# A change to a kernel

A Trainium2 kernel in Tile for eight cores. Each change is traced through the code before it is run; then its result is given, and at the end why.

## The inputs

From the reference program:

~~~python
D_MODEL = 1024
BATCH = 1
SEQ = 256
DEPTH = 2
DEC_BATCH = 1
DEC_SEQ = 512
PAST_LEN = 128
N_MIXERS = 2
D_FF = 2816
FFN_RESIDUAL_WEIGHT = 0.5
CONV_WIDTH = 31
CONV_HALF = CONV_WIDTH // 2
N_HEADS = 8
QK_NOPE_DIM = 128
QK_ROPE_DIM = 64
V_HEAD_DIM = 128
Q_LORA_RANK = 384
KV_LORA_RANK = 256
ROPE_THETA = 10000.0
Q_BLOCK = 128
NORM_EPS = 1e-6
kernel_name = 'hybrid_conformer_mla_encoder'
~~~

The reference program's inputs, by name, type and shape, before any split over the cores:

~~~text
x_prompt: bfloat16 [1, 256, 1024]
x_sample: bfloat16 [1, 512, 1024]
l0_ffn1_pre_g: bfloat16 [1024]
l0_ffn1_w_gate: bfloat16 [1024, 2816]
l0_ffn1_w_up: bfloat16 [1024, 2816]
l0_ffn1_w_down: bfloat16 [2816, 1024]
l0_ffn1_post_g: bfloat16 [1024]
l0_mix_pre_g: bfloat16 [1024]
l0_conv_w_pw1: bfloat16 [1024, 2048]
l0_conv_b_pw1: bfloat16 [2048]
l0_conv_w_dw: bfloat16 [31, 1024]
l0_conv_b_dw: bfloat16 [1024]
l0_conv_ln_g: bfloat16 [1024]
l0_conv_ln_b: bfloat16 [1024]
l0_conv_w_pw2: bfloat16 [1024, 1024]
l0_conv_b_pw2: bfloat16 [1024]
l0_mix_post_g: bfloat16 [1024]
l0_ffn2_pre_g: bfloat16 [1024]
l0_ffn2_w_gate: bfloat16 [1024, 2816]
l0_ffn2_w_up: bfloat16 [1024, 2816]
l0_ffn2_w_down: bfloat16 [2816, 1024]
l0_ffn2_post_g: bfloat16 [1024]
l1_ffn1_pre_g: bfloat16 [1024]
l1_ffn1_w_gate: bfloat16 [1024, 2816]
l1_ffn1_w_up: bfloat16 [1024, 2816]
l1_ffn1_w_down: bfloat16 [2816, 1024]
l1_ffn1_post_g: bfloat16 [1024]
l1_mix_pre_g: bfloat16 [1024]
l1_mla_w_dq: bfloat16 [1024, 384]
l1_mla_q_norm_g: bfloat16 [384]
l1_mla_w_uq: bfloat16 [384, 1536]
l1_mla_w_dkv: bfloat16 [1024, 320]
l1_mla_kv_norm_g: bfloat16 [256]
l1_mla_w_uk: bfloat16 [256, 1024]
l1_mla_w_uv: bfloat16 [256, 1024]
l1_mla_w_o: bfloat16 [1024, 1024]
l1_mix_post_g: bfloat16 [1024]
l1_ffn2_pre_g: bfloat16 [1024]
l1_ffn2_w_gate: bfloat16 [1024, 2816]
l1_ffn2_w_up: bfloat16 [1024, 2816]
l1_ffn2_w_down: bfloat16 [2816, 1024]
l1_ffn2_post_g: bfloat16 [1024]
~~~

## The kernel

This version passes the check below.

~~~python
import ml_dtypes
import numpy as np
import concourse.bass as bass
from concourse import mybir
BF = mybir.dt.bfloat16
F16 = mybir.dt.float16
F32 = mybir.dt.float32
I32 = mybir.dt.int32
ALU = mybir.AluOpType
ACTF = mybir.ActivationFunctionType
AX = mybir.AxisListType
MANUAL = {mybir.EngineType.PE, mybir.EngineType.Pool}
GROUPS = [list(range(8))]
C8 = ("core_a", "core_b", "hbm")
EPS = 1e-6
HS = 1.0 / 16.0
def input_shard_spec():
    spec = {}
    for p in ("l0_ffn1", "l0_ffn2", "l1_ffn1", "l1_ffn2"):
        spec[p + "_w_gate"] = (None, C8)
        spec[p + "_w_up"] = (None, C8)
        spec[p + "_w_down"] = (C8, None)
    spec["l0_conv_w_dw"] = (None, C8)
    spec["l0_conv_b_dw"] = (C8,)
    spec["l1_mla_w_uq"] = (None, C8)
    spec["l1_mla_w_uk"] = (None, C8)
    spec["l1_mla_w_uv"] = (None, C8)
    return spec
def _tables():
    t = {}
    t["ident"] = np.eye(128).astype(ml_dtypes.bfloat16)
    rot = np.zeros((128, 128), np.float32)
    for i in range(64):
        for a in (0, 64):
            for b in (0, 64):
                rot[a + i, b + i] = 1.0
    t["dup"] = rot
    rev = np.zeros((31, 31), np.float32)
    rev[np.arange(31), 30 - np.arange(31)] = 1.0
    t["rev"] = rev.astype(ml_dtypes.bfloat16)
    zz = np.zeros((128, 8, 240), np.float32)
    for g in range(8):
        for c in range(16):
            zz[g * 16 + c, g, 112 + c] = 1.0
    t["zz"] = zz.reshape(128, 8 * 240).astype(ml_dtypes.bfloat16)
    mk = np.zeros((128, 16), np.float32)
    mk[np.arange(128), np.arange(128) % 16] = 0.5
    t["mask"] = mk
    inv = 10000.0 ** (-np.arange(0, 64, 2, dtype=np.float32) / 64)
    pos = np.arange(512, dtype=np.float32)
    ang = pos[None, :] * inv.astype(np.float32)[:, None]
    cos, sin = np.cos(ang), np.sin(ang)
    tab = np.concatenate([cos, cos, sin, sin], 0).astype(np.float32)
    for nm, n in (("p", 32), ("s", 64)):
        tt = tab[:, : 8 * n].reshape(128, n, 8).transpose(0, 2, 1)
        tq = tab[:, : 8 * n].reshape(128, n // 32, 32, 8).transpose(0, 1, 3, 2)
        t["ropeq_" + nm] = np.ascontiguousarray(tq).reshape(128, 8 * n)
        t["ropek_" + nm] = np.ascontiguousarray(tt.transpose(1, 0, 2))
    return t
def kernel(tc, ins, outs):
    nc = tc.nc
    V, S, T, G = nc.vector, nc.scalar, nc.tensor, nc.gpsimd
    tabs = {k: nc.inline_tensor(v, name="tab_" + k) for k, v in _tables().items()}
    from contextlib import ExitStack
    with ExitStack() as es:
        cp = es.enter_context(tc.sbuf_pool(name="const", bufs=1))
        wk = es.enter_context(tc.sbuf_pool(name="work", bufs=2))
        pp = es.enter_context(tc.psum_pool(name="psum", bufs=1))
        def ps(shape, tag, bufs):
            return pp.tile(shape, F32, name=tag, tag=tag, bufs=bufs)
        def ps_gu(shape): return ps(shape, "gu", 3)
        def ps_y(shape): return ps(shape, "yy", 2)
        def ps_red(shape): return ps(shape, "red", 2)
        def ps_st(shape): return ps(shape, "st", 1)
        def ffnw_tile(nm):
            return cp.tile([128, 8704], BF, name=nm, tag="ffnw", bufs=2)
        xin = ffnw_tile("xin")[:, 0:6144].rearrange("p (t d) -> p t d", t=6)
        xs_src = ins["x_sample"][:, :, :].rearrange("o (t p) d -> p (o t) d", p=128)
        vec0 = cp.tile([8, 128], BF, name="vec0")
        ident = cp.tile([128, 128], BF, name="ident")
        nc.sync.dma_start(out=xin[:, 0:2, :], in_=xs_src[:, 0:2, :])
        nc.scalar.dma_start(out=vec0[:], in_=ins["l0_ffn1_pre_g"][:].rearrange("(m p) -> m p", p=128))
        nc.scalar.dma_start(out=ident[:], in_=tabs["ident"][:, :])
        nc.sync.dma_start(out=xin[:, 2:4, :], in_=xs_src[:, 2:4, :])
        vec1 = cp.tile([96, 128], BF, name="vec1")
        vec2 = cp.tile([64, 128], BF, name="vec2")
        col = {}
        def vload(tile, row, nm, rows):
            nc.sync.dma_start(out=tile[row:row + rows, :], in_=ins[nm][:].rearrange("(m p) -> m p", p=128))
        W = {}
        pend = []
        def ld(out, in_, key):
            pend.append((out, in_, key))
        DEP = mybir.DependencyInfo(mybir.DependencyClass.Sync, mybir.DependencyReason.DATA)
        def release(k, trig):
            for _ in range(k):
                if pend:
                    i = nc.sync.dma_start(out=pend[0][0], in_=pend[0][1])
                    del pend[0]
                    if trig is not None:
                        tc.add_manual_dep(i.ins, trig.ins.name, DEP, reason="dma turn")
        last_trig = [None]
        def need(key):
            ix = [i for i, e in enumerate(pend) if e[2] == key]
            if ix:
                release(ix[-1] + 1, last_trig[0])
        def load_ffn(p):
            w = ffnw_tile(p + "w")
            wg = w[:, 0:2816].rearrange("p (k f) -> p k f", k=8)
            wu = w[:, 2816:5632].rearrange("p (k f) -> p k f", k=8)
            wd = w[:, 5632:8704].rearrange("p (k f) -> p k f", k=3)
            ld(wg, ins[p + "_w_gate"][:, :].rearrange("(k p) f -> p k f", p=128), p)
            ld(wu, ins[p + "_w_up"][:, :].rearrange("(k p) f -> p k f", p=128), p)
            d = ins[p + "_w_down"]
            ld(wd[:, 0:2, :], d[0:256, :].rearrange("(k p) f -> p k f", p=128), p)
            ld(wd[0:96, 2, :], d[256:352, :], p)
            W[p] = (wg, wu, wd)
        load_ffn("l0_ffn1")
        release(2, None)
        nc.sync.dma_start(out=xin[:, 4:6, :], in_=ins["x_prompt"][:, :, :].rearrange("o (t p) d -> p (o t) d", p=128))
        pid = nc.sync.partition_id()
        x_p = ins["x_prompt"][:, :, :].rearrange("o (u r) d -> r (o u) d", r=8)
        x_s = ins["x_sample"][:, :, :].rearrange("o (u r) d -> r (o u) d", r=8)
        xrow = cp.tile([96, 1024], BF, name="xrow")
        nc.sync.dma_start(out=xrow[0:32, :], in_=x_p[bass.ds(pid, 1), :, :].rearrange("o u d -> (o u) d"))
        nc.sync.dma_start(out=xrow[32:96, :], in_=x_s[bass.ds(pid, 1), :, :].rearrange("o u d -> (o u) d"))
        release(99, None)
        r1 = 0
        for nm, rows in (("l0_ffn1_pre_g", 8), ("l0_ffn1_post_g", 8), ("l0_mix_pre_g", 8), ("l0_conv_b_pw1", 16),
                         ("l0_conv_ln_g", 8), ("l0_conv_ln_b", 8), ("l0_conv_b_pw2", 8), ("l0_mix_post_g", 8),
                         ("l0_ffn2_pre_g", 8), ("l0_ffn2_post_g", 8)):
            vload(vec1, r1, nm, rows)
            col[nm] = (0, r1, rows)
            r1 += rows
        r2 = 0
        for nm, rows in (("l1_ffn1_pre_g", 8), ("l1_ffn1_post_g", 8), ("l1_mix_pre_g", 8), ("l1_mix_post_g", 8),
                         ("l1_ffn2_pre_g", 8), ("l1_ffn2_post_g", 8), ("l1_mla_q_norm_g", 3), ("l1_mla_kv_norm_g", 2)):
            vload(vec2, r2, nm, rows)
            col[nm] = (1, r2, rows)
            r2 += rows
        def wtile(nm, key, k, f, t):
            t = t.rearrange("p (k f) -> p k f", k=k)
            src = ins[key][:, :].rearrange("(k p) f -> p k f", p=128)
            step = max(1, 2048 // f)
            for i in range(0, k, step):
                ld(t[:, i:min(i + step, k), :], src[:, i:min(i + step, k), :], key)
            return t
        w_dw = cp.tile([31, 128], BF, name="w_dw")
        nc.sync.dma_start(out=w_dw[:], in_=ins["l0_conv_w_dw"][:, :])
        bdw8 = cp.tile([8, 16], BF, name="bdw8")
        nc.sync.dma_start(out=bdw8[:], in_=ins["l0_conv_b_dw"][:].rearrange("(g c) -> g c", c=16))
        rev = cp.tile([31, 31], BF, name="rev")
        nc.sync.dma_start(out=rev[:], in_=tabs["rev"][:, :])
        zz = cp.tile([128, 8, 240], BF, name="zz")
        nc.sync.dma_start(out=zz[:], in_=tabs["zz"][:, :].rearrange("p (g f) -> p g f", g=8))
        mask = cp.tile([128, 16], F32, name="mask")
        nc.sync.dma_start(out=mask[:], in_=tabs["mask"][:, :])
        dup = cp.tile([128, 128], F32, name="dup")
        nc.sync.dma_start(out=dup[:], in_=tabs["dup"][:, :])
        ropeq, ropek = {}, {}
        for nm, n in (("p", 32), ("s", 64)):
            ropeq[nm] = cp.tile([128, 8 * n], F32, name="ropeq" + nm)
            nc.sync.dma_start(out=ropeq[nm][:], in_=tabs["ropeq_" + nm][:, :])
            ropek[nm] = cp.tile([128, n], F32, name="ropek" + nm)
            nc.sync.dma_start(out=ropek[nm][:], in_=tabs["ropek_" + nm][bass.ds(pid, 1), :, :].rearrange("o p u -> (o p) u"))
        pw1 = wtile("pw1", "l0_conv_w_pw1", 8, 2048, cp.tile([128, 16384], BF, name="pw1", tag="pw1")[:])
        release(99, None)
        pw2 = wtile("pw2", "l0_conv_w_pw2", 8, 1024, cp.tile([128, 8192], BF, name="pw2", tag="pw2")[:])
        load_ffn("l0_ffn2")
        load_ffn("l1_ffn1")
        mw = cp.tile([128, 16384], BF, name="mlaw", tag="pw1")
        wdq = wtile("wdq", "l1_mla_w_dq", 8, 384, mw[:, 0:3072])
        wdkv = wtile("wdkv", "l1_mla_w_dkv", 8, 320, mw[:, 3072:5632])
        wuq = wtile("wuq", "l1_mla_w_uq", 3, 192, mw[:, 5632:6208])
        wuk = wtile("wuk", "l1_mla_w_uk", 2, 128, mw[:, 6208:6464])
        wuv = wtile("wuv", "l1_mla_w_uv", 2, 128, mw[:, 6464:6720])
        wo = wtile("wo", "l1_mla_w_o", 8, 1024, cp.tile([128, 8192], BF, name="wo", tag="pw2")[:])
        load_ffn("l1_ffn2")
        ones = cp.tile([128, 128], BF, name="ones")
        V.memset(ones[:], 1.0)
        ones16 = cp.tile([128, 128], F16, name="ones16")
        V.memset(ones16[:], 1.0)
        ones_r = cp.tile([1, 128], F32, name="ones_r")
        V.memset(ones_r[:], 1.0)
        eps_r = {}
        for D, sc in ((1024.0, 1.0), (1024.0, HS * HS), (384.0, 1.0), (256.0, 1.0)):
            eps_r[D, sc] = cp.tile([1, 64], F32, name="eps%d_%d" % (D, int(1 / sc)))
            V.memset(eps_r[D, sc][:], D * EPS * sc)
        xT = {"p": cp.tile([128, 8, 32], F32, name="xTp"), "s": cp.tile([128, 8, 64], F32, name="xTs")}
        gv = [cp.tile([128, 128], F32, name="gv%d" % i) for i in range(2)]
        gpre0 = cp.tile([128, 8], F32, name="gpre0")
        def own_rows():
            for h in range(2):
                pt = ps_y([128, 4, 96])
                for m in range(4):
                    T.matmul(pt[:, m, :], lhsT=xrow[:, (4 * h + m) * 128:(4 * h + m + 1) * 128], rhs=ident[0:96, 0:96], start=True, stop=True)
                S.activation(xT["p"][:, 4 * h:4 * h + 4, :], pt[:, :, 0:32], ACTF.Copy)
                V.tensor_copy(xT["s"][:, 4 * h:4 * h + 4, :], pt[:, :, 32:96])
        def vec_cols():
            for i, (vt, rows) in enumerate(((vec1, r1), (vec2, r2))):
                pt = ps_red([128, 128])
                T.matmul(pt[:, 0:rows], lhsT=vt[0:rows, :], rhs=ident[0:rows, 0:rows], start=True, stop=True)
                V.tensor_copy(gv[i][:, 0:rows], pt[:, 0:rows])
        def gvec(nm):
            i, r, rows = col[nm]
            return gv[i][:, r:r + rows]
        def bc_tok(vec, m, n):
            return vec.unsqueeze(2).to_broadcast([128, m, n])
        def bc_m(t, m, n):
            return t.unsqueeze(1).to_broadcast([128, m, n])
        def wt(shape, dt, tag, bufs=1):
            return wk.tile(shape, dt, name=tag, tag=tag, bufs=bufs)
        C2, K1, K0 = 0.3753038, -3.3351957143849575, 4.999704952909316
        def rsqrt(v, n, tag):
            y, t, u, q, r = (wt([128, n], F32, tag + z) for z in ("ry", "rt", "ru", "rq", "rr"))
            V.tensor_scalar(y[:].bitcast(I32), v.bitcast(I32), -0.5, 1597463007.0, op0=ALU.mult, op1=ALU.add)
            V.tensor_tensor(t[:], v, y[:], op=ALU.mult)
            V.tensor_tensor(u[:], t[:], y[:], op=ALU.mult)
            V.scalar_tensor_tensor(q[:], u[:], K1, u[:], op0=ALU.add, op1=ALU.mult)
            V.scalar_tensor_tensor(r[:], q[:], K0, y[:], op0=ALU.add, op1=ALU.mult)
            return r
        def sumsq(src, m, n, tag, eps):
            st = ps_st([128, n])
            T.matmul(st[:], lhsT=ones_r[:], rhs=eps_r[eps][:, 0:n], start=True, stop=False)
            sq = wt([128, m, n], BF, tag + "sq")
            S.activation(sq[:], src, ACTF.Square)
            for k in range(m):
                T.matmul(st[:], lhsT=ones[:], rhs=sq[:, k, :], start=False, stop=(k == m - 1))
            return st
        def post(x, y, gname, mult, esc, n, tag):
            st = sumsq(y, 8, n, tag, (1024.0, esc))
            yg = wt([128, 8, n], F32, tag + "yg")
            V.tensor_tensor(yg[:], y, bc_tok(gvec(gname), 8, n), op=ALU.mult)
            r = rsqrt(st[:], n, tag)
            t = wt([128, 8, n], F32, tag + "t")
            V.scalar_tensor_tensor(t[:], yg[:], mult * C2 * 32.0, bc_m(r[:], 8, n), op0=ALU.mult, op1=ALU.mult)
            V.tensor_tensor(x, x, t[:], op=ALU.add)
        def pre(x, gname, n, tag):
            st = sumsq(x, 8, n, tag, (1024.0, 1.0))
            xg = wt([128, 8, n], F32, tag + "yg")
            V.tensor_tensor(xg[:], x, bc_tok(gvec(gname), 8, n), op=ALU.mult)
            r = rsqrt(st[:], n, tag)
            xn = wt([128, 8, n], F16, tag + "xn")
            V.scalar_tensor_tensor(xn[:], xg[:], C2 * 32.0, bc_m(r[:], 8, n), op0=ALU.mult, op1=ALU.mult)
            return xn
        REL = 2
        def coll(out, in_, stream, whole, **kw):
            with tc.collective(replica_groups=GROUPS, shared_outs=[whole], sems=1, stream=stream) as cc:
                (recv,) = cc.sems
                inc = cc.remote_dma_broadcast_einops(out, in_, remote_sem=recv, **kw)
                cc.wait_inc(recv, inc, acquire=[whole])
                trig = cc.last_trigger
            last_trig[0] = trig
            release(REL, trig)
        MM = lambda cols: max(cols / 1950.0, 0.0262)
        NRM = 3.6
        xnT = cp.tile([128, 6144], F16, name="xnT", tag="pw2")
        xnT = {"s": xnT[:, 0:4096].rearrange("p (k t) -> p k t", k=8), "p": xnT[:, 4096:6144].rearrange("p (k t) -> p k t", k=8)}
        def first_norm(nm, seq, tiles):
            c = len(tiles)
            ss, y, t, u = (wt([128, c], F32, nm + z) for z in ("ry", "rt", "ru", "rq"))
            r = wt([128, c], F32, nm + "rr")
            for i, tt in enumerate(tiles):
                sq = wt([128, 1024], BF, nm + "ag", 1)
                if i % 2 == 0:
                    S.activation(sq[:], xin[:, tt, :], ACTF.Square, accum_out=ss[:, i:i + 1])
                else:
                    V.tensor_tensor_reduce(sq[:], xin[:, tt, :], xin[:, tt, :], 1.0, 0.0, ALU.mult, ALU.add, ss[:, i:i + 1])
            V.tensor_scalar(ss[:], ss[:], 1024.0 * EPS, None, op0=ALU.add)
            V.tensor_scalar(y[:].bitcast(I32), ss[:].bitcast(I32), -0.5, 1597463007.0, op0=ALU.mult, op1=ALU.add)
            V.tensor_tensor(t[:], ss[:], y[:], op=ALU.mult)
            V.tensor_tensor(u[:], t[:], y[:], op=ALU.mult)
            V.scalar_tensor_tensor(t[:], u[:], K1, u[:], op0=ALU.add, op1=ALU.mult)
            V.scalar_tensor_tensor(r[:], t[:], K0, y[:], op0=ALU.add, op1=ALU.mult)
            for i, tt in enumerate(tiles):
                dg = wt([128, 128], F16, "dg0", 2)
                V.tensor_scalar(dg[:], ident[:], r[:, i:i + 1], C2 * 32.0, op0=ALU.mult, op1=ALU.mult)
                t0 = (tt - (4 if seq == "p" else 0)) * 128
                for h in range(2):
                    pt = ps_y([128, 4, 128])
                    for m in range(4):
                        k = 4 * h + m
                        T.matmul(pt[:, m, :], lhsT=xin[:, tt, k * 128:(k + 1) * 128], rhs=dg[:], start=True, stop=True)
                    if h == 0:
                        V.tensor_tensor(xnT[seq][:, 0:4, t0:t0 + 128], pt[:], bc_tok(gpre0[:, 0:4], 4, 128), op=ALU.mult)
                    else:
                        for m in range(4):
                            S.activation(xnT[seq][:, 4 + m, t0:t0 + 128], pt[:, m, :], ACTF.Copy, scale=gpre0[:, 4 + m:5 + m])
                yield 0.9, 0
        def ffn(ck, p, u0, n, first=None):
            nm, seq = ck
            N = 8 * n
            x = xT[seq][:, :, u0:u0 + n]
            if first is None:
                xn = pre(x, p + "_pre_g", n, nm)
                yield 0.3, NRM
                ag = wt([128, 8, N], F16, nm + "ag", 1)
                coll(ag[:], xn[:].rearrange("p m f -> p (m f)"), nm, ag[:], repeat="R p f -> S p R f")
                yield 0, 2.9, None, 1
                agv = ag[:].rearrange("p r (k f) -> p k r f", k=8)
                src = lambda k: agv[:, k]
            else:
                yield from first_norm(nm, seq, first)
                yield 0, 1.0, None, 1
                src = lambda k: xnT[seq][:, k, 8 * u0:8 * u0 + N]
            need(p)
            wg, wu, wd = W[p]
            h = wt([128, 3, N], F16, nm + "h", 1)
            for t in range(3):
                fw = 128 if t < 2 else 96
                if 2 * N <= 512:
                    gu = ps_gu([128, 2, N])
                    ga, ua = gu[:, 0, :], gu[:, 1, :]
                else:
                    g1, g2 = ps_gu([128, N]), ps_gu([128, N])
                    ga, ua = g1[:], g2[:]
                for d, w in ((ga, wg), (ua, wu)):
                    for k in range(8):
                        T.matmul(d[0:fw, :], lhsT=w[:, k, t * 128:t * 128 + fw], rhs=src(k), start=(k == 0), stop=(k == 7))
                sg = wt([128, N], F32, "sg", 3)
                S.activation(sg[0:fw, :], ga[0:fw, :], ACTF.Silu)
                V.scalar_tensor_tensor(h[0:fw, t, :], sg[0:fw, :], HS, ua[0:fw, :], op0=ALU.mult, op1=ALU.mult)
                yield 16 * MM(N), 0, None, 1
            snd = wt([128, 8, 8, n], F16, nm + "snd", 1)
            sv = snd[:].rearrange("p s m f -> p m s f")
            q = 2 if 2 * N <= 512 else 1
            for mp in range(0, 8, 2 * q):
                ys = [ps_y([128, q, 8, n]) for _ in range(2)]
                def mm(i, j, ts):
                    m = mp + i * q + j
                    for t in ts:
                        fw = 128 if t < 2 else 96
                        T.matmul(ys[i][:, j, :, :], lhsT=wd[0:fw, t, m * 128:(m + 1) * 128], rhs=h[0:fw, t, :], start=(t == 0), stop=(t == 2))
                mm(0, 0, (0, 1))
                mm(1, 0, (0, 1))
                for i in range(2):
                    mm(i, 0, (2,))
                    for j in range(1, q):
                        mm(i, j, (0, 1, 2))
                    yv = ys[i][:] if first is None else ys[i][:].rearrange("p q s f -> p q (s f)").rearrange("p q (f s) -> p q s f", s=8)
                    if i == 0:
                        V.tensor_copy(sv[:, mp + i * q:mp + i * q + q], yv)
                    else:
                        S.activation(sv[:, mp + i * q:mp + i * q + q], yv, ACTF.Copy)
                last = mp + 2 * q == 8
                yield 6 * q * MM(N), 0.8 * last, None, not last
            rcv = wt([128, 8, N], F16, nm + "rcv", 1)
            coll(rcv[:], snd[:].rearrange("p s m f -> p s (m f)"), nm, rcv[:], rearrange="R p S f -> S p R f")
            yield 0, 2.9
            red = ps_red([128, 8, n])
            for r in range(8):
                T.matmul(red[:].rearrange("p m f -> p (m f)"), lhsT=ident[:], rhs=rcv[:, r, :], start=(r == 0), stop=(r == 7))
            yield 8 * MM(N), 0.6
            post(x, red[:], p + "_post_g", 0.5, HS * HS, n, nm)
            yield 0.3, NRM + 0.9
        convM = cp.tile([128, 8, 5, 128], BF, name="convM")
        bdw = cp.tile([128, 8], F32, name="bdw")
        def conv_setup():
            pt = ps_y([128, 64])
            T.matmul(pt[:, 0:31], lhsT=w_dw[:], rhs=rev[:], start=True, stop=True)
            wtr = cp.tile([128, 48], BF, name="wtr")
            V.memset(wtr[:], 0.0)
            V.tensor_copy(wtr[:, 8:39], pt[:, 0:31])
            b8 = cp.tile([8, 8, 16], BF, name="b8")
            V.tensor_copy(b8[:], bdw8[:].unsqueeze(1).to_broadcast([8, 8, 16]))
            pb = ps_y([128, 64])
            T.matmul(pb[:, 0:8], lhsT=b8[:].rearrange("g q c -> g (q c)"), rhs=ident[0:8, 0:8], start=True, stop=True)
            V.tensor_copy(bdw[:], pb[:, 0:8])
            E = cp.tile([128, 8, 40], F32, name="convE")
            pe = ps_y([128, 8, 40])
            for g in range(8):
                for p in range(8):
                    o = (7 - p) * 16
                    T.matmul(pe[:, g, :], lhsT=zz[:, g, o:o + 128], rhs=wtr[:, 7 - p:47 - p], start=(p == 0), stop=(p == 7))
            V.tensor_copy(E[:], pe[:])
            for g in range(8):
                G.tensor_tensor(convM[:, g, :, :].rearrange("p s (q c) -> p s q c", c=16),
                                  E[:, g, :].rearrange("p (s q) -> p s q", q=8).unsqueeze(3).to_broadcast([128, 5, 8, 16]),
                                  mask[:].unsqueeze(1).unsqueeze(1).to_broadcast([128, 5, 8, 16]), op=ALU.mult)
        cin = {}
        for nm, n in (("p", 32), ("s", 64)):
            cin[nm] = cp.tile([128, 8, n + 4], F16, name="cin" + nm)
            V.memset(cin[nm][:], 0.0)
        def conv(ck, u0, n, v0, nv):
            nm, seq = ck
            x = xT[seq][:, :, u0:u0 + n]
            xn = pre(x, "l0_mix_pre_g", n, nm)
            yield 0.3, NRM
            need("l0_conv_w_pw1")
            b1 = gvec("l0_conv_b_pw1")
            halves = []
            for o in (8, 0):
                pa = ps_gu([128, 8, n])
                for m in range(8):
                    for k in range(8):
                        T.matmul(pa[:, m, :], lhsT=pw1[:, k, (o + m) * 128:(o + m + 1) * 128], rhs=xn[:, k, :], start=(k == 0), stop=(k == 7))
                ta = wt([128, 8, n], F32, nm + ("t" if o else "yg"))
                V.tensor_tensor(ta[:], pa[:], bc_tok(b1[:, o:o + 8], 8, n), op=ALU.add)
                if o:
                    S.activation(ta[:], ta[:], ACTF.Tanh, scale=0.5)
                halves.append(ta)
                yield 64 * MM(n), 0
            h = wt([128, 8, n], F16, nm + "xn")
            V.scalar_tensor_tensor(h[:], halves[0][:], 1.0, halves[1][:], op0=ALU.add, op1=ALU.mult)
            yield 0, 1.1
            ci = cin[seq][:, :, 2 + u0:2 + u0 + n]
            coll(ci, h[:], nm, ci, rearrange="R (g c) S f -> S (R c) g f", sizes={"c": 16})
            done.add(nm + "_cin")
            yield 0, 1.9, ("A_cin" if nm == "B" else None)
            n = nv
            ci = cin[seq]
            pc = ps_gu([128, 8, n])
            for g in range(8):
                for s in range(5):
                    T.matmul(pc[:, g, :], lhsT=convM[:, g, s, :], rhs=ci[:, g, v0 + 4 - s:v0 + 4 - s + n], start=(s == 0), stop=(s == 4))
            cs = wt([128, 8, n], F16, nm + "xn")
            V.tensor_tensor(cs[:], pc[:], bc_tok(bdw[:], 8, n), op=ALU.add)
            yield 40 * MM(n), 0.6
            cr = wt([128, 8, n], F16, nm + "rcv", 1)
            coll(cr[:], cs[:], nm, cr[:], rearrange="R (S c) g f -> S (g c) R f", sizes={"c": 16})
            yield 0, 1.9
            x = xT[seq][:, :, v0:v0 + n]
            mu = ps_st([128, n])
            for k in range(8):
                T.matmul(mu[:], lhsT=ones16[:], rhs=cr[:, k, :], start=(k == 0), stop=(k == 7))
            mus = wt([128, n], F32, nm + "mu")
            V.tensor_scalar(mus[:], mu[:], 1.0 / 1024.0, None, op0=ALU.mult)
            d = wt([128, 8, n], F32, nm + "yg")
            V.tensor_tensor(d[:], cr[:], bc_m(mus[:], 8, n), op=ALU.subtract)
            yield 0.3, 1.6
            st = sumsq(d[:], 8, n, nm, (1024.0, 1.0))
            dg = wt([128, 8, n], F32, nm + "t")
            V.tensor_tensor(dg[:], d[:], bc_tok(gvec("l0_conv_ln_g"), 8, n), op=ALU.mult)
            r = rsqrt(st[:], n, nm)
            V.scalar_tensor_tensor(dg[:], dg[:], C2 * 32.0, bc_m(r[:], 8, n), op0=ALU.mult, op1=ALU.mult)
            V.tensor_tensor(dg[:], dg[:], bc_tok(gvec("l0_conv_ln_b"), 8, n), op=ALU.add)
            h2 = wt([128, 8, n], F16, nm + "xn")
            S.activation(h2[:], dg[:], ACTF.Silu)
            yield 0.3, NRM + 0.9
            need("l0_conv_w_pw2")
            yield from proj_post(x, h2, pw2, n, nm, "l0_mix_post_g", "l0_conv_b_pw2")
        def proj_post(x, h2, w, n, tag, gname, bname):
            py = ps_gu([128, 8, n])
            for m in range(8):
                for k in range(8):
                    T.matmul(py[:, m, :], lhsT=w[:, k, m * 128:(m + 1) * 128], rhs=h2[:, k, :], start=(k == 0), stop=(k == 7))
            y = py
            if bname is not None:
                y = wt([128, 8, n], F32, tag + "t")
                V.tensor_tensor(y[:], py[:], bc_tok(gvec(bname), 8, n), op=ALU.add)
            yield 64 * MM(n), 0.9
            post(x, y[:], gname, 1.0, 1.0, n, tag)
            yield 0.3, NRM + 0.9
        wuqr = cp.tile([128, 3, 128], BF, name="wuqr")
        wdkr = cp.tile([128, 8, 128], BF, name="wdkr")
        def mla_setup():
            need("l1_mla_w_uv")
            for dst, src, o in ((wuqr, wuq, 128), (wdkr, wdkv, 256)):
                V.tensor_copy(dst[:, :, 0:64], src[:, :, o:o + 64])
                V.tensor_scalar(dst[:, :, 64:96], src[:, :, o + 32:o + 64], -1.0, None, op0=ALU.mult)
                V.tensor_copy(dst[:, :, 96:128], src[:, :, o:o + 32])
        SC = float((128 + 64) ** -0.5)
        KN, VT, AL = {}, {}, {}
        for seq, c in (("p", 1), ("s", 2)):
            KN[seq] = wt([128, 256 * c], F16, "kn" + seq)
            VT[seq] = wt([128, 2 * c, 128], F16, "vt" + seq)
            AL[seq] = wt([128, c, 8, 6, 32], F16, "al" + seq)
        def mla(ck, ci, u0):
            nm, seq = ck
            n, N = 32, 256
            nc_ = 1 if seq == "p" else 2
            x = xT[seq][:, :, u0:u0 + n]
            xn = pre(x, "l1_mix_pre_g", n, nm)
            yield 0.3, NRM
            if "mla_setup" not in done:
                done.add("mla_setup")
                mla_setup()
            own = wt([128, 6, n], F16, nm + "own")
            pq = ps_gu([128, 6, n])
            for i in (5, 0, 1, 2, 3, 4):
                for k in range(8):
                    lw = wdq[:, k, i * 128:(i + 1) * 128] if i < 3 else (wdkv[:, k, (i - 3) * 128:(i - 2) * 128] if i < 5 else wdkr[:, k, :])
                    T.matmul(pq[:, i, :], lhsT=lw, rhs=xn[:, k, :], start=(k == 0), stop=(k == 7))
            kr2 = wt([128, n], F32, nm + "kr")
            V.tensor_tensor(kr2[:], pq[:, 5, :], ropek[seq][:, u0:u0 + n], op=ALU.mult)
            yield 48 * MM(n), 0.6
            pk = ps_st([128, n])
            T.matmul(pk[:], lhsT=dup[:], rhs=kr2[:], start=True, stop=True)
            V.tensor_copy(own[:, 5, :], pk[:])
            for a, b, gname, D in ((0, 3, "l1_mla_q_norm_g", 384.0), (3, 5, "l1_mla_kv_norm_g", 256.0)):
                m = b - a
                st = sumsq(pq[:, a:b, :], m, n, nm, (D, 1.0))
                cg = wt([128, 8, n], F32, nm + "yg")
                V.tensor_tensor(cg[:, 0:m, :], pq[:, a:b, :], bc_tok(gvec(gname), m, n), op=ALU.mult)
                r = rsqrt(st[:], n, nm)
                V.scalar_tensor_tensor(own[:, a:b, :], cg[:, 0:m, :], C2 * D ** 0.5, bc_m(r[:], m, n), op0=ALU.mult, op1=ALU.mult)
            yield 0.5, NRM + 2.4
            al = AL[seq][:, ci]
            alf = al.rearrange("p r k f -> p r (k f)")
            coll(alf, own[:].rearrange("p k f -> p (k f)"), nm, alf, repeat="R p f -> S p R f")
            yield 0, 2.5
            qn = wt([128, N], F16, nm + "qn")
            qr = wt([128, N], F16, nm + "qr")
            ckc = wt([128, 2, N], F16, nm + "h")
            V.tensor_copy(ckc[:].rearrange("p k (r f) -> p k r f", r=8), al[:, :, 3:5, :].rearrange("p r k f -> p k r f"))
            p1 = ps_gu([128, N])
            for k in range(2):
                T.matmul(p1[:], lhsT=wuk[:, k, :], rhs=al[:, :, 3 + k, :], start=(k == 0), stop=(k == 1))
            S.activation(KN[seq][:, ci * 256:ci * 256 + 256], p1[:], ACTF.Copy)
            pv = ps_y([128, 2, 128])
            for t in range(2):
                for k in range(2):
                    T.matmul(pv[:, t, :], lhsT=ckc[:, k, t * 128:(t + 1) * 128], rhs=wuv[:, k, :], start=(k == 0), stop=(k == 1))
            S.activation(VT[seq][:, 2 * ci:2 * ci + 2, :], pv[:], ACTF.Copy)
            done.add(nm + "_kv")
            p2 = ps_gu([128, N])
            for k in range(3):
                T.matmul(p2[:], lhsT=wuq[:, k, 0:128], rhs=al[:, :, k, :], start=(k == 0), stop=(k == 2))
            V.tensor_copy(qn[:], p2[:])
            p3 = ps_gu([128, N])
            for k in range(3):
                T.matmul(p3[:], lhsT=wuqr[:, k, :], rhs=al[:, :, k, :], start=(k == 0), stop=(k == 2))
            V.tensor_tensor(qr[:], p3[:], ropeq[seq][:, ci * 256:ci * 256 + 256], op=ALU.mult)
            yield 1.5, 0.6, {"P": None, "A": "B_kv", "B": "A_kv"}[nm]
            NK = 256 * nc_
            nt = NK // 128
            kn = KN[seq]
            kr = AL[seq][:, :, :, 5, :].rearrange("p c r f -> p (c r) f")
            pT = wt([128, nt, N], F16, nm + "snd")
            pes, dgs = [], []
            for t in range(2):
                sc = ps_gu([128, NK])
                T.matmul(sc[:], lhsT=qn[:, t * 128:(t + 1) * 128], rhs=kn[:], start=True, stop=False)
                T.matmul(sc[:], lhsT=qr[:, t * 128:(t + 1) * 128], rhs=kr, start=False, stop=True)
                mx = wt([128, 1], F32, nm + "mx", 2)
                V.reduce_max(mx[:], sc[:], axis=AX.X)
                ng = wt([128, 1], F32, nm + "nm", 2)
                V.tensor_scalar(ng[:], mx[:], -SC, None, op0=ALU.mult)
                pe = wt([128, NK], F16, seq + "pe", 2)
                sm = wt([128, 1], F32, nm + "sm", 2)
                S.activation(pe[:], sc[:], ACTF.Exp, bias=ng[:], scale=SC, accum_out=sm[:])
                ri = wt([128, 1], F32, nm + "ri", 2)
                V.reciprocal(ri[:], sm[:])
                dg = wt([128, 128], F16, seq + "dg", 2)
                V.tensor_scalar(dg[:], ident[:], ri[:], None, op0=ALU.mult)
                pes.append(pe)
                dgs.append(dg)
            yield 4 * MM(NK), 2.0
            for t in range(2):
                pt = ps_y([128, nt, 128])
                for j in range(nt):
                    T.matmul(pt[:, j, :], lhsT=pes[t][:, j * 128:(j + 1) * 128], rhs=dgs[t][:], start=True, stop=True)
                V.tensor_copy(pT[:, :, t * 128:(t + 1) * 128], pt[:])
                yield nt * MM(128), 0.7
            po = ps_gu([128, N])
            for j in range(nt):
                T.matmul(po[:], lhsT=VT[seq][:, j, :], rhs=pT[:, j, :], start=(j == 0), stop=(j == nt - 1))
            os_ = wt([128, 8, n], F16, nm + "xn")
            S.activation(os_[:].rearrange("p s f -> p (s f)"), po[:], ACTF.Copy)
            yield nt * MM(N), 0.5
            orr = wt([128, 8, n], F16, nm + "rcv")
            coll(orr[:], os_[:], nm, orr[:], rearrange="R p S f -> S p R f")
            yield 0, 1.9
            need("l1_mla_w_o")
            yield from proj_post(x, orr, wo, n, nm, "l1_mix_post_g", None)
        def store(ck, u0):
            nm, seq = ck
            xb = wt([128, 8, 32], BF, nm + "xn")
            V.tensor_copy(xb[:], xT[seq][:, :, u0:u0 + 32])
            row = wt([32, 1024], BF, nm + "snd")
            for h in range(2):
                pr = ps_y([32, 512])
                for m in range(4):
                    T.matmul(pr[:, m * 128:(m + 1) * 128], lhsT=xb[:, 4 * h + m, :], rhs=ident[:], start=True, stop=True)
                if h == 0:
                    V.tensor_copy(row[:, 0:512], pr[:])
                else:
                    S.activation(row[:, 512:1024], pr[:], ACTF.Copy)
            yield 0.5, 0.7
            full = cp.tile([32, 8, 1024], BF, name=nm + "full", tag={"P": "pw1", "A": "pw2", "B": "ffnw"}[nm], bufs=(2 if nm == "B" else 1))
            coll(full[:], row[:], nm, full[:], repeat="R p f -> S p R f")
            o = outs[0 if seq == "p" else 1]
            nc.sync.dma_start(out=o[0, u0 * 8:u0 * 8 + 256, :].rearrange("(u r) d -> u r d", r=8), in_=full[:])
            yield 0, 0
        done = set()
        def program(ck, ci, a, b, tiles):
            yield from ffn(ck, "l0_ffn1", *a, first=tiles)
            yield from conv(ck, *a, *b)
            yield from ffn(ck, "l0_ffn2", *b)
            yield from ffn(ck, "l1_ffn1", *b)
            yield from mla(ck, ci, b[0])
            yield from ffn(ck, "l1_ffn2", *b)
            yield from store(ck, b[0])
        def setup():
            own_rows()
            yield 1.0, 4.0
            vec_cols()
            yield 0.1, 0.5
            conv_setup()
            yield 0, 0
        CP, CA, CB = ("P", "p"), ("A", "s"), ("B", "s")
        progs = [setup(), program(CA, 0, (0, 34), (0, 32), (0, 1, 2)), program(CB, 1, (34, 30), (32, 32), (3,)),
                 program(CP, 0, (0, 32), (0, 32), (4, 5))]
        starts = [14.0, 0.0, 5.0, 11.0]
        pt = ps_red([128, 128])
        T.matmul(pt[:, 0:8], lhsT=vec0[:], rhs=ident[0:8, 0:8], start=True, stop=True)
        V.tensor_copy(gpre0[:], pt[:, 0:8])
        with tc.manual_schedule(engines=MANUAL):
            state = [[starts[i], None, i, g, 0] for i, g in enumerate(progs)]
            now = 0.0
            while state:
                can = [e for e in state if e[1] is None or e[1] in done]
                due = [e for e in can if e[0] <= now]
                if due:
                    e = min(due, key=lambda e: (e[4], e[2]))
                else:
                    e = min(can, key=lambda e: (e[0], e[2]))
                now = max(now, e[0])
                try:
                    step = next(e[3])
                except StopIteration:
                    state.remove(e)
                    continue
                now += step[0]
                e[0] = now + step[1]
                e[1] = step[2] if len(step) > 2 else None
                e[4] = step[3] if len(step) > 3 else 0
~~~

## The check

Each version is built for the chip and then run in the instruction-level simulator with its race detector on. The run must end, and the outputs must be finite and agree with the reference within bounds. A version can fail by a data race, a semaphore race, a deadlock, NaN or inf, wrong values, a read of memory that it has not written, or a refusal by the build. The simulator fills memory that was never written with NaN and refuses most reads of bytes that still belong to an earlier tile. Tile gives a tile its slot at its first write; tiles of one tag take their slots in the order in which the code first writes them, while other ready work may be reordered; a deadlock over slots is found when the kernel is built. The race detector takes semaphore waits and drains, with what follows from them, as order. Queue order serves between TensorE's matmuls and transposes, except in the row-tile case below; on another engine it does not order a compute instruction's write after an earlier compute instruction's read, whatever the distance. It also counts as data races, when nothing orders them, two engines on one PSUM bank and 32-partition quadrant, reads included; two matmuls from different row tiles of one tiling mode into one bank and quadrant; and two Pool instructions in which different Q7 cores both read or both write the same 16 partitions, the cores being counted from each operand's start partition. A wait on an engine's compute instruction covers its earlier compute instructions. Most reads of SBUF or PSUM bytes last written under another tensor's name are refused, padding included.

## Change 1, to the kernel above

~~~diff
--- before.py
+++ after.py
@@ -68,9 +68,8 @@
         pp = es.enter_context(tc.psum_pool(name="psum", bufs=1))
         def ps(shape, tag, bufs):
             return pp.tile(shape, F32, name=tag, tag=tag, bufs=bufs)
-        def ps_gu(shape): return ps(shape, "gu", 3)
-        def ps_y(shape): return ps(shape, "yy", 2)
-        def ps_red(shape): return ps(shape, "red", 2)
+        def ps_gu(shape): return ps(shape, "acc", 7)
+        ps_y = ps_red = ps_gu
         def ps_st(shape): return ps(shape, "st", 1)
         def ffnw_tile(nm):
             return cp.tile([128, 8704], BF, name=nm, tag="ffnw", bufs=2)
@@ -176,16 +175,22 @@
         wuv = wtile("wuv", "l1_mla_w_uv", 2, 128, mw[:, 6464:6720])
         wo = wtile("wo", "l1_mla_w_o", 8, 1024, cp.tile([128, 8192], BF, name="wo", tag="pw2")[:])
         load_ffn("l1_ffn2")
+        warm = cp.tile([1, 2], F32, name="warm")
+        V.memset(warm[:], 0.0)
+        S.activation(warm[:, 0:1], warm[:, 1:2], ACTF.Silu)
         ones = cp.tile([128, 128], BF, name="ones")
         V.memset(ones[:], 1.0)
         ones16 = cp.tile([128, 128], F16, name="ones16")
         V.memset(ones16[:], 1.0)
-        ones_r = cp.tile([1, 128], F32, name="ones_r")
-        V.memset(ones_r[:], 1.0)
-        eps_r = {}
-        for D, sc in ((1024.0, 1.0), (1024.0, HS * HS), (384.0, 1.0), (256.0, 1.0)):
-            eps_r[D, sc] = cp.tile([1, 64], F32, name="eps%d_%d" % (D, int(1 / sc)))
-            V.memset(eps_r[D, sc][:], D * EPS * sc)
+        eps_r = cp.tile([32, 64], F16, name="eps_r")
+        V.memset(eps_r[:], 1.1533203125)
+        eps_l = {}
+        for D, sc, K, l in ((1024.0, 1.0, 7, 1.2683868408203125e-4), (1024.0, HS * HS, 7, 1.2683868408203125e-4 * HS * HS),
+                            (384.0, 1.0, 19, 1.7523765563964844e-05), (256.0, 1.0, 7, 3.170967102050781e-05)):
+            assert abs(K * l * 1.1533203125 / (D * EPS * sc) - 1.0) < 1e-6
+            e = cp.tile([32, 128], BF, name="eps%d_%d" % (D, int(1 / sc)))
+            V.memset(e[:], l)
+            eps_l[D, sc] = e[0:K, :], eps_r[0:K, :]
         xT = {"p": cp.tile([128, 8, 32], F32, name="xTp"), "s": cp.tile([128, 8, 64], F32, name="xTs")}
         gv = [cp.tile([128, 128], F32, name="gv%d" % i) for i in range(2)]
         gpre0 = cp.tile([128, 8], F32, name="gpre0")
@@ -221,7 +226,7 @@
             return r
         def sumsq(src, m, n, tag, eps):
             st = ps_st([128, n])
-            T.matmul(st[:], lhsT=ones_r[:], rhs=eps_r[eps][:, 0:n], start=True, stop=False)
+            T.matmul(st[:], lhsT=eps_l[eps][0], rhs=eps_l[eps][1][:, 0:n], start=True, stop=False)
             sq = wt([128, m, n], BF, tag + "sq")
             S.activation(sq[:], src, ACTF.Square)
             for k in range(m):
@@ -601,7 +606,7 @@
         CP, CA, CB = ("P", "p"), ("A", "s"), ("B", "s")
         progs = [setup(), program(CA, 0, (0, 34), (0, 32), (0, 1, 2)), program(CB, 1, (34, 30), (32, 32), (3,)),
                  program(CP, 0, (0, 32), (0, 32), (4, 5))]
-        starts = [14.0, 0.0, 5.0, 11.0]
+        starts = [20.0, 9.0, 10.0, 18.0]
         pt = ps_red([128, 128])
         T.matmul(pt[:, 0:8], lhsT=vec0[:], rhs=ident[0:8, 0:8], start=True, stop=True)
         V.tensor_copy(gpre0[:], pt[:, 0:8])
~~~

### Trace

1. The diff, hunk by hunk.
- PSUM helpers: tags "gu" (3), "yy" (2) and "red" (2) become one tag "acc" with 7 slots. "st" keeps 1.
- Constants: adds `warm` [1,2] with one memset and one Silu. `ones_r` and the four fp32 `eps_r` rows go. They are replaced by one fp16 `eps_r` [32,64], four bf16 tiles [32,128], and a dict `eps_l` of sliced pairs.
- `sumsq`: the seeding matmul of `st` takes K=7 or 19 rows in place of 1.
- `starts`: [14, 0, 5, 11] becomes [20, 9, 10, 18], so the order in which instructions are emitted can move.

2. PSUM space. Shapes reaching "acc": `[128, 4, 128]` is 512 fp32, or 2048 bytes; `[128, NK]` with NK=512 is the same; `[128, 8, 34]` is 1088 bytes; `[32, 512]` is 2048. Each is at most one bank. 7 + 1 = 8 banks of 8, so it fits.

3. Can a shared bank expose stale bytes or a collision? Each live tile keeps its own bank. Partial tiles: `ga[0:fw, :]` is written and read on 0:96 when t=2. `pt[:, 0:rows]`, `pt[:, 0:31]` and `pb[:, 0:8]` are read exactly as written. The `[128, 4, 96]` tile of `own_rows` is filled by four matmuls before the Copy of `0:32` and the copy of `32:96`. The Trainium skill says that a `first_mm` clears the bank's bits. In `ys`, `mm(i, 0, (2,))` ends the j=0 group before the j=1 group starts, so no open group is cleared. Closed.

4. Slot deadlock: PE follows emission order, so which tiles wait on a later PE instruction for their release? `pq` does: the second `cg` reuses tag `nm+"yg"` (1 slot), whose reader needs `r`, hence the `st` matmuls after the yield. That is one tile per program. `sc` of B does as well: `seq + "pe"` has 2 slots shared by A and B, so B's `Exp` waits for A's `pt` matmuls; that is 2 tiles. `red` and `py` are read by VectorE and ScalarE without needing later matmuls. A pessimistic sum is two `sc`, one `pq` of P, and one or two tiles of the current step, below 7. The scheduler takes from a pool of free slots, so a held tile does not block the other six. Closed.

5. Emission order at the start, by hand. MM(272)=0.1395, MM(240)=0.1231, MM(256)=0.1313.
- A: tiles at 9.0, 9.9, 10.8; now 11.7; sleeps to 12.7.
- B: tile 3 at 11.7; now 12.6; sleeps to 13.6.
- A: gate/up from 12.7 to 14.93, 17.16, 19.40 (B has the same low priority and a higher index).
- P is due: tile 4 to 20.30. Setup is due: `own_rows` to 21.30, next at 25.30. P tile 5 to 22.20.
- A: four down steps of 0.837, to 25.54; next at 26.34.
- Setup: `vec_cols` at 25.54, next at 26.14. B: t=0 to 27.61.
- Setup: `conv_setup` at 27.61. Then A's `coll`.

6. Does any reader now precede its writer in the trace? `gv` is first read in A's `post`, after A's collective at 27.61 and a sleep of 2.9; `vec_cols` came at 25.54. `xT` is first read there too; `own_rows` came at 20.30. `convM` and `bdw` are written at 27.61, long before `pc`. B and P reach `post` later still. `gpre0` is written before the loop. The suspicion closes.

7. Tag "pw2" has one slot: `xnT`, then `pw2`, then `wo`, then A's `full`. The first `pw2` DMA is issued by `release(REL, trig)` in A's first `coll`, at 27.61. `xnT` was first written at 9, and P's last write came in the step ending at 22.20, so the order of first writes is kept. The DMA must wait for P's gate/up reads of `xnT`. Does A need `pw2` on PE before them? A still has a reduction, `post` (sleep 4.5), `pre` (3.6), two 1.7 us halves and three more sleeps before `proj_post`. P's 3 × 2.1 us and B's remaining work of about 7 us fit in those gaps. No cycle. `xin` in "ffnw" is released after P's `first_norm`, already emitted.

8. Does the order of A and B in `mla` flip? If B scored before A, A's `pt` might be emitted before B's while A's `Exp` waits for B's "spe" slots: a hang. A starts first, wins every tie by its lower index, and both programs have the same steps and sleeps after the conv, where B also waits for "A_cin". So A adds "A_kv" first and waits; B's addition wakes both, and A is ready earlier. A's two `pt` steps then precede or interleave safely with B's: B's `pes[0]` needs only A's `pes[0]` freed. This is argued from priorities rather than stepped to the end, so some doubt remains.

9. The constants. 1.1533203125 = 1181/1024, exact in fp16. 1.2683868e-4 = 133/2^20, or (133/128)·2^-13, exact in bf16; times 2^-8 is still exact. 1.75237656e-5 = (147/128)·2^-16 and 3.17096710e-5 = (133/128)·2^-15 are exact. Products: 7 × 1.26838684e-4 × 1.15332031 = 1.02399942e-3 against 1.024e-3, relative error 5.7e-7. The D=384 case: 19 × 1.75237656e-5 × 1.15332031 = 3.8399978e-4, error 5.7e-7. The D=256 case is a quarter of the first. All asserts hold.

10. The seeding matmul. The lhsT `[K,128]` and rhs `[K, n]`, n ≤ 34 of 64, both start at partition 0 and have K rows. Memsets cover all 32 rows before rows 0:7 or 0:19 are read. bf16 against fp16 is the pairing of `wg` with `xnT`. All 128 output partitions are written with `start=True`; the `ones` matmuls follow with K=128 from row 0, so no second row tile of one mode appears. No other line uses `ones_r`, and no line indexes the old dict.

11. Names and `warm`. The tile names eps1024_1, eps1024_256, eps384_1 and eps256_1 are distinct, and differ from `eps_r`. `warm` is memset on VectorE over both elements, then ScalarE reads element 1 and writes element 0; the tracked dependency orders this. Silu(0) is finite and nobody reads it. SBUF: 1536 bytes go, about 1.2 KiB comes.

12. Weighing. No fault has been found in values, operands, memory or emission order. The riskiest change is the new `starts` with first-write order: setup must precede the first `post`, and the trace puts `vec_cols` at 25.54 and the reader after 30. The shared "acc" tag is held below its 7 slots by the count in step 4. The forecast is a pass, with a slot deadlock as the residual risk.

Verdict before the run: it passes the check (chance of passing: 86 in 100).

### Result

The version passed the check.

## Why change 1 passed

A near version read memory that it had not written, or went out of bounds:

~~~text
concourse.bass_interp.WorkerFailure: Worker process crashed during simulation: 1 (exit code 1), 2 (exit code 1), 3 (exit code 1), 4 (exit code 1), 5 (exit code 1), 6 (exit code 1), 7 (exit code 1)
Worker 1 raised RuntimeError: Attempt to read data for sbuf tensor gv0_195 (id: 40) accessed memory that's uninitialized
(The other workers' errors are in this exception's `raised`, and on stderr.)
~~~

From that version to this one:

~~~diff
--- before.py
+++ after.py
@@ -607,5 +607,5 @@
         progs = [setup(), program(CA, 0, (0, 34), (0, 32), (0, 1, 2)), program(CB, 1, (34, 30), (32, 32), (3,)),
                  program(CP, 0, (0, 32), (0, 32), (4, 5))]
-        starts = [20.0, 0.0, 5.0, 16.0]
+        starts = [20.0, 9.0, 10.0, 18.0]
         pt = ps_red([128, 128])
         T.matmul(pt[:, 0:8], lhsT=vec0[:], rhs=ident[0:8, 0:8], start=True, stop=True)
~~~

The easiest break is emission order. `gv` is filled only by `vec_cols`, in the `setup` program, while A's first `post` reads it through `gvec(gname)`. Dependencies follow the order in which the code writes instructions, so the reader must be emitted after that copy.

`starts = [20.0, 9.0, 10.0, 18.0]` keeps this order. A's collective is emitted only at 27.61, so its reduction cannot come before 30.51. `own_rows` is emitted at 20.30 and `vec_cols` at 25.54.

The near version's `starts = [20.0, 0.0, 5.0, 16.0]` ran A ahead. By the loop's arithmetic its collective comes at 16.61. `own_rows` follows at 20.38 and sets setup's next turn to 25.38, because of `yield 1.0, 4.0`. A's reduction is emitted at 21.38, B's last gate/up step at 22.50, and A's `post` at 24.47, before `vec_cols`. This agrees with the message, which names `gv0`, the tile that holds `l0_ffn1_post_g`. It does not name the reader; by the same arithmetic `vec_cols` comes at 26.24, and A's `post` is the only reader of `gv` emitted before it. The rule comes from the message and the check: most reads of never-written memory are refused.

Elsewhere, seven "acc" slots plus one "st" fill the eight banks. The new seed operands are memset over all 32 rows before `e[0:K, :]` is read.

The trace in hindsight. The forecast was right. Steps 5 and 6 decided it: they run the scheduling loop and place `vec_cols` at 25.54, before A's first `post`; the recount agrees. Step 7 is false in "three more sleeps before `proj_post`": after the two halves `conv` has six, of 1.1, 1.9, 0.6, 1.9, 1.6 and 4.5. That only widens the gap it relied on. The run settles the doubt left in steps 4 and 8 over slots of "acc" and `seq + "pe"`: the build found no cycle. Step 8 rested on a priority argument that was not stepped to its end. Its "B's addition wakes both" is false: if A adds "A_kv" first, that condition is already met when B yields on it, so only A is woken; the order it argues for is not changed by this. On a chip: not run.

To carry over. When start times in a hand-scheduled kernel change, run the scheduling loop with its numbers and check that each setup write, here `vec_cols` filling `gv`, is emitted before the first program step that reads it.
